# A change to a kernel

A Trainium2 kernel in Tile. Each change is traced through the code before it is run; then its result is given, and at the end why.

## The reference

~~~python
import jax, jax.numpy as jnp
from jax import lax
import numpy as np
D_MODEL = 2048
BATCH = 1
SEQ = 512
DEPTH = 1
HEAD_DIM = 128
N_HEADS_A = D_MODEL // 256
N_KV_A = max(1, N_HEADS_A // 4)
N_HEADS_B = D_MODEL // 256
GRID_W = 64
NA_ROWS = 8
NA_COLS = 16
Q_BLOCK = 128
ROPE_THETA = 10000.0
ROPE_AXIS_DIM = HEAD_DIM // 2
D_FF = -(-(8 * D_MODEL) // (3 * 256)) * 256
NORM_EPS = 1e-6
IN_SPLITS = (
    N_HEADS_A * HEAD_DIM,
    N_KV_A * HEAD_DIM,
    N_KV_A * HEAD_DIM,
    N_HEADS_B * HEAD_DIM,
    N_HEADS_B * HEAD_DIM,
    N_HEADS_B * HEAD_DIM,
    D_MODEL,
    D_MODEL,
)
D_IN = sum(IN_SPLITS)
kernel_name = "hybrid_gqa_natten_gated_encoder_block"
def rms_norm(x, w):
    xf = x.astype(jnp.float32)
    y = xf * lax.rsqrt(jnp.mean(xf * xf, axis=-1, keepdims=True) + NORM_EPS)
    return (y * w.astype(jnp.float32)).astype(x.dtype)
def axial_rope_tables(S):
    t = jnp.arange(S, dtype=jnp.int32)
    row = (t // GRID_W).astype(jnp.float32)
    col = (t % GRID_W).astype(jnp.float32)
    inv = ROPE_THETA ** (-jnp.arange(0, ROPE_AXIS_DIM, 2, dtype=jnp.float32) / ROPE_AXIS_DIM)
    ang = jnp.concatenate([row[:, None] * inv[None], col[:, None] * inv[None]], axis=-1)
    return jnp.cos(ang), jnp.sin(ang)
def apply_rope(x, cos, sin):
    xf = x.astype(jnp.float32).reshape(*x.shape[:-1], HEAD_DIM // 2, 2)
    x0, x1 = xf[..., 0], xf[..., 1]
    c = cos[None, :, None, :]
    s = sin[None, :, None, :]
    out = jnp.stack([x0 * c - x1 * s, x0 * s + x1 * c], axis=-1)
    return out.reshape(x.shape).astype(x.dtype)
def global_gqa(q, k, v):
    B, S, HQ, hd = q.shape
    KVH = k.shape[2]
    G = HQ // KVH
    nb = S // Q_BLOCK
    scale = hd ** -0.5
    qb = q.reshape(B, nb, Q_BLOCK, KVH, G, hd).transpose(1, 0, 2, 3, 4, 5)
    def one_block(qblk):
        s = jnp.einsum('bqkgd,bskd->bkgqs', qblk, k).astype(jnp.float32) * scale
        p = jax.nn.softmax(s, axis=-1).astype(v.dtype)
        return jnp.einsum('bkgqs,bskd->bqkgd', p, v)
    o = lax.map(one_block, qb)
    return o.transpose(1, 0, 2, 3, 4, 5).reshape(B, S, HQ * hd)
def neighbourhood_attention(q, k, v, rpb):
    B, S, H, hd = q.shape
    rows = S // GRID_W
    kr = min(NA_ROWS, rows)
    nk = kr * NA_COLS
    nb = S // Q_BLOCK
    scale = hd ** -0.5
    t = jnp.arange(S, dtype=jnp.int32)
    r = t // GRID_W
    col = t % GRID_W
    rs = jnp.clip(r - kr // 2, 0, rows - kr)
    cs = jnp.clip(col - NA_COLS // 2, 0, GRID_W - NA_COLS)
    key_r = rs[:, None, None] + jnp.arange(kr, dtype=jnp.int32)[None, :, None]
    key_c = cs[:, None, None] + jnp.arange(NA_COLS, dtype=jnp.int32)[None, None, :]
    shape3 = (S, kr, NA_COLS)
    idx = (key_r * GRID_W + key_c).reshape(nb, Q_BLOCK, nk)
    rel_r = jnp.broadcast_to(key_r - r[:, None, None] + (NA_ROWS - 1), shape3).reshape(nb, Q_BLOCK, nk)
    rel_c = jnp.broadcast_to(key_c - col[:, None, None] + (NA_COLS - 1), shape3).reshape(nb, Q_BLOCK, nk)
    qb = q.reshape(B, nb, Q_BLOCK, H, hd).transpose(1, 0, 2, 3, 4)
    def one_block(args):
        qblk, ib, rr, rc = args
        kb = k[:, ib]
        vb = v[:, ib]
        bias = rpb[:, rr, rc].astype(jnp.float32)
        s = jnp.einsum('bqhd,bqnhd->bhqn', qblk, kb).astype(jnp.float32) * scale + bias[None]
        p = jax.nn.softmax(s, axis=-1).astype(v.dtype)
        return jnp.einsum('bhqn,bqnhd->bqhd', p, vb)
    o = lax.map(one_block, (qb, idx, rel_r, rel_c))
    return o.transpose(1, 0, 2, 3, 4).reshape(B, S, H * hd)
def setup_inputs(seed: int = 0) -> dict:
    key = jax.random.key(seed)
    ks = jax.random.split(key, 20)
    f32 = jnp.float32
    D = D_MODEL
    def w(k, shape, fan_in):
        return jax.random.normal(k, shape, f32) * (fan_in ** -0.5)
    def gain(k, shape):
        return 1.0 + 0.05 * jax.random.normal(k, shape, f32)
    return {
        "x": jax.random.normal(ks[0], (BATCH, SEQ, D), f32),
        "c": jax.random.normal(ks[1], (BATCH, D), f32),
        "w_ada": w(ks[2], (DEPTH, D, 6 * D), D) * 0.5,
        "b_ada": 0.02 * jax.random.normal(ks[3], (DEPTH, 6 * D), f32),
        "norm1_w": gain(ks[4], (DEPTH, D)),
        "w_in": w(ks[5], (DEPTH, D, D_IN), D),
        "q_norm_w": gain(ks[6], (DEPTH, HEAD_DIM)),
        "k_norm_w": gain(ks[7], (DEPTH, HEAD_DIM)),
        "nat_rpb": 0.1 * jax.random.normal(ks[8], (DEPTH, N_HEADS_B, 2 * NA_ROWS - 1, 2 * NA_COLS - 1), f32),
        "w_oa": w(ks[9], (DEPTH, N_HEADS_A * HEAD_DIM, D), N_HEADS_A * HEAD_DIM),
        "w_ob": w(ks[10], (DEPTH, N_HEADS_B * HEAD_DIM, D), N_HEADS_B * HEAD_DIM),
        "w_out": w(ks[11], (DEPTH, D, D), D),
        "norm2_w": gain(ks[12], (DEPTH, D)),
        "w_ffn_gate": w(ks[13], (DEPTH, D, D_FF), D),
        "w_ffn_up": w(ks[14], (DEPTH, D, D_FF), D),
        "w_ffn_down": w(ks[15], (DEPTH, D_FF, D), D_FF),
        "final_w": gain(ks[16], (D,)),
    }
def reference(x, c, w_ada, b_ada, norm1_w, w_in, q_norm_w, k_norm_w, nat_rpb,
              w_oa, w_ob, w_out, norm2_w, w_ffn_gate, w_ffn_up, w_ffn_down, final_w):
    B, S, D = x.shape
    cos, sin = axial_rope_tables(S)
    offs = np.cumsum(IN_SPLITS)[:-1].tolist()
    c_act = jax.nn.silu(c)
    for l in range(DEPTH):
        mod = c_act @ w_ada[l] + b_ada[l]
        sh1, sc1, g1, sh2, sc2, g2 = [m[:, None, :] for m in jnp.split(mod, 6, axis=-1)]
        h = rms_norm(x, norm1_w[l]) * (1.0 + sc1) + sh1
        proj = h @ w_in[l]
        qa, ka, va, qb, kb, vb, ga, gb = jnp.split(proj, offs, axis=-1)
        qa = qa.reshape(B, S, N_HEADS_A, HEAD_DIM)
        ka = ka.reshape(B, S, N_KV_A, HEAD_DIM)
        va = va.reshape(B, S, N_KV_A, HEAD_DIM)
        qa = apply_rope(rms_norm(qa, q_norm_w[l]), cos, sin)
        ka = apply_rope(rms_norm(ka, k_norm_w[l]), cos, sin)
        ya = global_gqa(qa, ka, va)
        yb = neighbourhood_attention(
            qb.reshape(B, S, N_HEADS_B, HEAD_DIM),
            kb.reshape(B, S, N_HEADS_B, HEAD_DIM),
            vb.reshape(B, S, N_HEADS_B, HEAD_DIM),
            nat_rpb[l])
        merged = jax.nn.sigmoid(ga) * (ya @ w_oa[l]) + jax.nn.sigmoid(gb) * (yb @ w_ob[l])
        x = x + g1 * (merged @ w_out[l])
        h2 = rms_norm(x, norm2_w[l]) * (1.0 + sc2) + sh2
        ff = (jax.nn.silu(h2 @ w_ffn_gate[l]) * (h2 @ w_ffn_up[l])) @ w_ffn_down[l]
        x = x + g2 * ff
    return rms_norm(x, final_w)
_drawn_inputs = setup_inputs
def setup_inputs(seed=0):
    import zlib
    import numpy as np
    out = dict(_drawn_inputs(seed))
    spreads = {}
    factors = {'b_ada': 3.074,
     'norm1_w': 8.0,
     'q_norm_w': 8.0,
     'k_norm_w': 8.0,
     'nat_rpb': 8.0,
     'norm2_w': 3.782}
    for name, (base, spread) in spreads.items():
        noise = np.random.default_rng([zlib.crc32(name.encode()), seed]).standard_normal(out[name].shape)
        drawn = base * np.exp(spread * noise) if base else spread * noise
        out[name] = __import__('jax').numpy.asarray(drawn.astype(out[name].dtype))
    for name, factor in factors.items():
        out[name] = (out[name] * factor).astype(out[name].dtype)
    return out
~~~

## The kernel

This version passes the check below. Parts that the changes do not touch are left out, as marked.

~~~python
import collections
import contextlib
import functools
import itertools
from contextlib import ExitStack
import numpy as np
import concourse.bass as bass
import concourse.tile as tile
from concourse import mybir
from concourse._compat import with_exitstack
from concourse.masks import make_identity
F32 = mybir.dt.float32
# ... lines 13 to 18 left out
D = 2048
T = 512
NT = T // P
# ... lines 22 to 56 left out
def moving_columns(w, *parts):
    w = w.copy()
    for rows, cols in parts:
        w[rows, cols] = streams_apart(w[rows, cols])
# ... lines 61 to 84 left out
def encoder_block(ctx: ExitStack, tc, xp, xT, c, ada1_w, ada2_w, b_ada, norm1_w, w_in, q_norm_w, k_norm_w, bias,
# ... lines 86 to 99 left out
    def more_buffers(raw, whl):
        wbufs["more"] = {"raw": raw, "whl": whl}
        taken.update({t: -1 - taken[t] for t in ("raw", "whl")})
# ... lines 103 to 113 left out
    dram = ctx.enter_context(tc.tile_pool(name="dram", bufs=1, space=bass.MemoryType.DRAM))
# ... lines 115 to 132 left out
        return ap.rearrange("p (h e i) -> p h i e", e=2, i=n // 2)
    def in_turn(o, n=256):
        return o.rearrange("p (h i e) -> p h i e", e=2, i=n // 2)
    def apart(o, n=256):
        return o.rearrange("p (h i e) -> p h e i", e=2, i=n // 2)
    def mm3(o, lh, ll, rh, rl, start, stop, n=0, **kw):
        if n:
            o, rh, rl = in_turn(o, n), streams(rh, n), streams(rl, n)
        nc.tensor.matmul(o, lh, rh, start=start, stop=False, **kw)
        nc.tensor.matmul(o, lh, rl, start=False, stop=False, **kw)
        nc.tensor.matmul(o, ll, rh, start=False, stop=stop, **kw)
    def unit(w, k0, nk, c0, ncol):
        raw = raw_tile()
        r3 = raw[:, :nk * ncol].rearrange("p (k n) -> p k n", k=nk)
        nc.sync.dma_start(r3, w[k0 * P:(k0 + nk) * P, c0:c0 + ncol].rearrange("(k p) n -> p k n", p=P))
        return raw[:, :nk * ncol], r3
    def wsplit(w, k0, nk, c0, ncol, eng=V):
        raw, _ = unit(w, k0, nk, c0, ncol)
        hi, lo = wtiles()
        split(hi[:, :nk * ncol], lo[:, :nk * ncol], raw, eng)
        v = lambda t: t[:, :nk * ncol].rearrange("p (k n) -> p k n", k=nk)
        return v(hi), v(lo)
    bg = []
    later = []
    soon = []
# ... lines 158 to 164 stand in the diff
    def pump():
        due = [f for n, f in soon if n <= 0]
        soon[:] = [(n - 1, f) for n, f in soon if n > 0]
        for f in due:
            f()
        if later:
            later.pop(0)()
        advance(bg)
        slot()
    def finish():
# ... lines 175 to 181 stand in the diff
            pump()
    def advance(work):
        if work:
            try:
                next(work[0])
            except StopIteration:
                work.pop(0)
                advance(work)
    def form1(ws, c0, g, xs, banks, evac):
        nk = 8 // g
        n = len(xs)
        for k0 in range(0, n, nk):
            m = min(nk, n - k0)
            for w, bs in zip(ws, banks):
                hi, lo = wsplit(w, k0, m, c0, g * P)
                for kk in range(m):
                    xh, xl = xs[k0 + kk]
                    for j in range(g):
                        sl = slice(j * P, (j + 1) * P)
                        mm3(bs[j], hi[:, kk, sl], lo[:, kk, sl], xh, xl, k0 + kk == 0, k0 + kk == n - 1, 256)
                    if kk == m // 2 - 1:
                        slot()
                pump()
        for wi, bs in enumerate(banks):
# ... lines 206 to 248 left out
    p_x = tc.alloc_tile_pool(name="p_x", bufs=1, side="right")
# ... lines 250 to 256 left out
    silu = p_x.tile([P, 1], F32, name="silu")
    S.activation(silu, ones[:, 0:1], AF.Silu)
    zero = lambda: p_x.tile([P, 1], F32, tag="zero", name="zero", bufs=1)
# ... lines 260 to 276 left out
    mod = {"pool": None, "queue": nc.gpsimd, "next": 0, "end": 112}
    fetched = collections.deque()
    behind = tc.keep_in_program_order
    def fetch():
        while mod["pool"] and len(fetched) < 3 and mod["next"] < mod["end"]:
            n = mod["next"]
            w = mod["pool"].tile([P, 1024], F32, tag="mw", name="mw", bufs=3)
            mod["queue"].dma_start(w, ada2_w[n * P:(n + 1) * P, :])
            fetched.append(w)
            mod["next"] += 1
# ... lines 287 to 291 left out
    def ada_acc(bias, done):
        acc = mod["pool"].tile([P, 1024], F32, tag="acc", name="acc", bufs=mod["accs"])
# ... lines 294 to 296 left out
        for k in range(KT):
            fetch()
            part = fetched.popleft()
# ... lines 300 to 309 left out
    def row_sum(acc, q, tag, dst, then=None):
        hl = [mod["pool"].tile([P, 512], F32R, tag="acc" + t, name="acc" + t, bufs=1) for t in "hl"]
        split(*hl, acc[:, q * 512:(q + 1) * 512], pin=behind)
        soon.append((2, lambda: row_products(hl, tag, dst, then)))
    def row_products(hl, tag, dst, then):
# ... lines 315 to 323 left out
        soon.append((2, keep))
    def ada_mod(k0, to):
        halves = [dram.tile([1, 512], F32, name=f"md{k0}{q}") for q in range(2)]
        def columns():
# ... lines 328 to 330 left out
            soon.append((2, lambda: ada_done(y, k0, 4, *to)))
        def done(acc):
            soon.append((1, functools.partial(row_sum, acc, 0, "Y", halves[0])))
            soon.append((4, functools.partial(row_sum, acc, 1, "Y", halves[1], lambda: soon.append((1, columns)))))
        return ada_acc(None, done)
    def ada_gate(col, dst):
        return ada_acc(col, lambda acc: soon.extend((1 + q, functools.partial(row_sum, acc, q, "YT"[q], dst[q]))
                                                    for q in range(2)))
    def rows(dst, src):
        for q in range(4):
            nc.gpsimd.dma_start(dst[:, q * 512:(q + 1) * 512], src[q].partition_broadcast(P).rearrange("p o d -> p (o d)"))
    p_h = tc.alloc_tile_pool(name="p_h", bufs=1, side="left")
    p_q = tc.alloc_tile_pool(name="p_q", bufs=1, side="left")
    st = lambda dt: p_q.tile([P, 512], dt, tag="st", name="st", bufs=2 * NT)
    q_acc = [st(F32) for _ in range(NT)]
    rp = p_q.tile([P, NT, 2, HD], F32, name="rp")
    g_acc = [p_x.tile([P, T], F32, name=f"g_acc{j}") for j in range(12)]
    xnT = [p_h.tile([P, T], F32, tag=f"h{k}l", name=f"xnT{k}") for k in range(KT)]
    sums = [p_x.tile([P, T], F32, name=f"sq_sum{e}") for e in range(2)]
    addends = list(sums)
    for k in range(KT):
# ... lines 352 to 355 left out
        sq = p_x.tile([P, T], F32, tag="sq", name="sq", bufs=5)
# ... lines 357 to 362 left out
        else:
            addends.append(sq)
# ... lines 365 to 368 left out
    call = p_x.tile([P, D], F32, name="call")
    upper = []
    for q in range(4):
# ... lines 372 to 376 left out
        else:
            upper.append((call[:, q * 512:(q + 1) * 512], cb))
# ... lines 379 to 388 left out
    def token_rstd():
        with tc.high_priority():
# ... lines 391 to 397 left out
            r = rsqrt_mean(ssq[:, :NT], D, NT, *(p_x.tile([P, 24], F32, tag=t, name=t, bufs=1) for t in ("first", "second")))
            rb = bank(next(turn))
            for i in range(NT):
                rows_spread[:] = [wide(rb, r[:, i:i + 1], i)]
            rw = p_x.tile([P, T], F32, name="rw")
            spread.append(S.activation(rw, rb, AF.Copy))
# ... lines 404 to 410 left out
    def ada1_part(k, j, y):
        raw = p_x.tile([P, D], F32, tag="raw", name="raw", bufs=3)
# ... lines 413 to 429 left out
    def features(k0, k1):
        with tc.high_priority():
            for k in range(k0, k1):
# ... lines 433 to 435 left out
                hT.append(pair(p_h, f"h{k}", T, 1))
# ... lines 437 to 443 left out
    def ada1_halves(j):
        half = D // 2
        raw = p_x.tile([P, D], F32, tag="raw", name="raw", bufs=3)
# ... lines 447 to 457 left out
        with tc.high_priority():
            with tc.issue_after((scaled(0) if j else rest).ins), tc.issue_after(rest.ins):
                V.scalar_tensor_tensor(raw[:, half:half + P], o, 1.0, ident, op0=ALU.mult, op1=ALU.mult, accum_out=y[:, 1:2])
            if j == 0:
                V.tensor_add(y[:, 0:1], y[:, 0:1], y[:, 1:2])
                first_scale.append(V.tensor_scalar(s1[:, 0:1], y[:, 0:1], n1[:, 0:1], sn[:, 0:1], op0=ALU.mult, op1=ALU.add))
            else:
                first_scale.append(V.scalar_tensor_tensor(t1[:, 0:1], y[:, 0:1], b_sh1[:, 0:1], y[:, 1:2], op0=ALU.add,
# ... lines 466 to 471 left out
    for k1 in range(1, KT + 1):
# ... lines 473 to 486 left out
        if k1 == KT:
            kv = []
            for i in range(NT):
                kv.append(st(F32))
                S.activation(kv[i], kv_b[i], AF.Copy)
        for c0, accs, ends in GROUPS:
            if k1 not in ends:
                continue
            a0 = ends[ends.index(k1) - 1]
            ws = {}
            for k in range(a0, k1, 2):
                m = min(2, k1 - k)
                hi, lo = wsplit(w_in, k, m, c0, 512)
                ws.update({k + e: (hi[:, e], lo[:, e]) for e in range(m)})
            for i, acc in enumerate(accs):
                sl = slice(i * P, (i + 1) * P)
                b = bank(next(turn))
                for k in range(a0, k1):
                    (wh, wl), (hh, hl) = ws[k], hT[k]
                    if accs is q_acc:
                        mm3(b, hh[:, sl], hl[:, sl], wh, wl, k == a0, k == k1 - 1, 256)
                    else:
                        mm3(b, wh[:, sl], wl[:, sl], hh, hl, k == a0, k == k1 - 1, 256)
                if a0 == 0:
                    S.activation(acc, b, AF.Copy)
                else:
                    V.tensor_add(acc, acc, b)
        if k1 < KT:
# ... lines 515 to 521 stand in the diff
            o = aside.tile([P, T], F32, tag="go", name="go")
            S.activation(o, b, AF.Sigmoid)
            nc.scalar.dma_start(dst[j], o)
        return evac
    def gates(dst, base, j0, j1):
        for j in range(j0, j1, 2):
            form1([w_in], base + j * P, 2, hT, [[bank("mm"), bank("mm")]], keep_gate(dst[j:]))
    def half(t, n=2):
        return t.rearrange("p (a q n) -> p a q n", q=2, n=256) if n == 2 else t.rearrange("p (q n) -> p q n", q=2)
    ORDER = (1, 2, 3, 5, 6, 7, 4)
    LATE = (1, 5, 6, 7, 4, 2, 3)
    HALVES = (1,), (2, 3), (5, 6), (7, 4)
    BANK = {1: "mm", 2: "mm", 3: "mm", 5: "mm", 6: "S", 7: "S", 4: "Y"}
    FIRST = {1: "S", 2: "S", 3: "Y", 5: "T", 6: "mm", 7: "mm", 4: "mm"}
    def stirred(b):
        for o in range(0, 4 * P, P):
            last = behind(nc.tensor.transpose(b[:, o:o + P], ident, ident))
        stir_last.append(last.ins)
    stir_last = []
    def after_stir():
        return tc.issue_after(stir_last.pop()) if stir_last else contextlib.nullcontext()
    def form_pool(name, side):
        return tc.alloc_tile_pool(name=name, bufs=1, side=side, reuse_waits="tile")
    def split7(parts, tiles, kinds):
        d = {}
# ... lines 547 to 552 left out
    def wforms(w, k0, c0, turned=False, late=False):
        rt = []
        for a in range(2):
            raw, r3 = unit(w, k0 + 2 * a, 2, c0, 512)
            rt.append((raw, r3[:, :, :256], r3[:, :, 256:]))
# ... lines 558 to 584 left out
    def xforms(pool, s, sa, sb):
# ... lines 586 to 591 left out
        if s == 1:
            put_off.append(late_split)
# ... lines 594 to 598 left out
        d.update({r: tuple(blk(h, n) for h in x56) for n, r in enumerate((5, 6))})
# ... lines 600 to 645 left out
    p_a = tc.alloc_tile_pool(name="p_a", bufs=1, side="right")
# ... lines 647 to 655 left out
    def norm_rope(src, nh, i, r, w, dst):
# ... lines 657 to 659 left out
        a, b, rot = (p_a.tile([P, 512], F32, tag="rt", name="rt", bufs=3) for _ in range(3))
# ... lines 661 to 672 left out
    kT = pair(p_a, "k", 2 * T, 1)
    def rstds(srcs, nh):
        ssq = small.tile([P, 16], F32, tag="ssq16", name="ssq16")[:, :NT * nh]
        for i, src in enumerate(srcs):
            head_ssq(src, nh, ssq[:, nh * i:nh * i + nh])
        r = rsqrt_mean(ssq, HD, NT * nh)
        return [r[:, nh * i:nh * i + nh] for i in range(NT)]
    def normed(srcs, nh, w, dst):
        rs = rstds(srcs, nh)
        for i, r in enumerate(rs):
            norm_rope(srcs[i], nh, i, r, w, dst)
            yield
    def values():
        for i in range(NT):
            v = st(F32R)
            vA.append((v[:, :256], v[:, 256:]))
            split(*vA[i], kv[i][:, 256:])
            if i % 2:
                yield
    vA = []
    q = pair(p_a, "q", 4 * T, 1)
    bg.extend([normed(kv, 2, nw["k"], kT), normed(q_acc, 4, nw["q"], q), values()])
    q1 = [st(F32) for _ in range(NT)]
    p_w = tc.alloc_tile_pool(name="p_w0", bufs=1, side="right")
    mod.update(pool=p_w, end=16, accs=1)
# ... lines 698 to 704 stand in the diff
        o = aside.tile([P, T], F32, tag="y", name="yo")
        S.activation(o.rearrange("p (h e i) -> p h e i", e=2, i=P), apart(yb), AF.Copy)
        nc.scalar.dma_start(y_d[h], o)
    def softmax(pool, src, scale, w, bufs=2):
        mx = small.tile([P, 1], F32, tag="mx", name="mx")
        V.reduce_max(mx, src, axis=AX.X)
        V.tensor_scalar(mx, mx, -scale, None, op0=ALU.mult)
        e = pool.tile([P, 512], F32, tag="e", name="e", bufs=bufs)[:, :w]
        sm = small.tile([P, 1], F32, tag="sm", name="sm")
        S.activation(e.rearrange("p (e i) -> p e i", e=2), src.rearrange("p (i e) -> p e i", e=2), AF.Exp, bias=mx, scale=scale,
                     accum_out=sm)
        rs = small.tile([P, 1], F32, tag="rs", name="rs")
        V.reciprocal(rs, sm)
        V.tensor_scalar(e, e, rs, None, op0=ALU.mult)
        return e
    def att_a(h, q, j, kv):
        kh, kl = (t[:, kv * T:(kv + 1) * T] for t in kT)
        vs = slice(kv * HD, (kv + 1) * HD)
        pts = []
        for i in range(NT):
            if i % 2 == 0:
                pts.append(pair(p_a, "pt", 2 * T, 3))
            sl = slice(j * T + i * P, j * T + (i + 1) * P)
            sc = bank("S")
            mm3(sc, q[0][:, sl], q[1][:, sl], kh, kl, True, True, T)
            e = softmax(p_a, sc, SCALE, T)
            tp = bank("T")
            for k in range(NT):
                nc.tensor.transpose(tp[:, k * P:(k + 1) * P], e[:, k * P:(k + 1) * P], ident)
            hi, lo = (t.rearrange("p (k q) -> p k q", k=NT)[:, :, i % 2 * P:(i % 2 + 1) * P] for t in pts[-1])
            split(hi, lo, tp.rearrange("p (k q) -> p k q", k=NT))
        yb = bank("Y")
        for n, pt in enumerate(pts):
            ys = yb[:, n * 256:(n + 1) * 256]
            for k in range(NT):
                ks = slice(k * 256, (k + 1) * 256)
                mm3(ys, vA[k][0][:, vs], vA[k][1][:, vs], pt[0][:, ks], pt[1][:, ks], k == 0, k == NT - 1, 256)
        keep_y(h, yb)
    for h in range(4):
        att_a(h, q, h, 0)
# ... lines 745 to 759 stand in the diff
    class Cut:
        def __init__(self, tiles, t):
            self.tiles, self.t0 = tiles, t * 256
        def __getitem__(self, ix):
            c = ix[2] if len(ix) > 2 else slice(0, 256)
            return self.tiles[ix[1]][:, self.t0 + c.start:self.t0 + c.stop]
    hs, whole = [], []
    def whole_features(s):
        if s == 0:
            p_o.append(tc.alloc_tile_pool(name="p_o", bufs=1, side="right", reuse_waits="tile"))
        f = (p_o[0].tile([P, 2048], F32, tag="c", name="hc", bufs=1) if s != 1 else
             p_o[0].tile([P, 2048 + 64], F32, tag="whl", name="hw", bufs=1)[:, :2048])
        for k in range(4):
            V.tensor_add(f[:, k * 512:(k + 1) * 512], *hT[4 * s + k])
        whole.append(f)
    def feature_forms(s):
        v = whole[s].rearrange("p (a q t n) -> p a q t n", a=2, q=2, t=2)
        a11, a21, a12, a22 = v[:, 0, :, 0], v[:, 0, :, 1], v[:, 1, :, 0], v[:, 1, :, 1]
        sa = p_o[0].tile([P, 1024], F32, tag="ta", name="sa", bufs=2)
        sb = p_o[0].tile([P, 1024], F32, tag="tb", name="sb", bufs=1)
        (sa0, sa1), (sb0, sb1) = ([t[:, i * 512:(i + 1) * 512].rearrange("p (q n) -> p q n", q=2) for i in range(2)] for t in (sa, sb))
        V.tensor_add(sa0, a21, a22)
        V.tensor_sub(sa1, sa0, a11)
        V.tensor_sub(sb0, a11, a21)
# ... lines 784 to 791 left out
        hs.append(d)
    wf, ff = (lambda n, f=f: functools.partial(f, n) for f in (whole_features, feature_forms))
    FORMS = [None, None, wf(0), wf(1), ff(0), wf(2), ff(1), ff(2), wf(3), ff(3)]
    later.extend(f or (lambda: None) for f in FORMS)
# ... lines 796 to 801 left out
    def gates7(n):
        c = []
        def dst():
            c.append(result())
# ... lines 806 to 820 left out
    wq.release()
    wq = None
    more_buffers(0, 0)
    p_w = tc.alloc_tile_pool(name="p_w", bufs=1, side="right")
    mod.update(pool=p_w, end=80, accs=2)
    mods.extend(ada_mod(k, (s2, b_sc2, n2, t2, b_sh2)) for k in range(4, KT, 4))
    g1_d, g2_d = ([dram.tile([1, 512], F32, name=f"g{n}d{q}") for q in range(4)] for n in (1, 2))
    mods.extend(ada_gate(c * D + q * 512, dst[q:]) for c, dst in ((2, g1_d), (5, g2_d)) for q in (0, 2))
    fetch()
    p_b = tc.alloc_tile_pool(name="p_b", bufs=1, side="right")
    def att_b(h, q, k, v, vs):
        bm = p_b.tile([P, 512], F32, tag="bm", name="bm", bufs=2)
# ... lines 833 to 838 left out
        pt = pair(p_b, "pt", 1024, 2)
        for gs, b2, o in (((1, 2), inner, 512), ((0, 3), edge, 0)):
# ... lines 841 to 844 left out
            s = p_b.tile([P, 512], F32, tag="sb", name="sb", bufs=2)
# ... lines 846 to 850 left out
            e = p_b.tile([P, 512], F32, tag="e", name="e", bufs=3)
# ... lines 852 to 854 left out
                             accum_out=sm[:, n:n + 1])
            V.reciprocal(rs, sm)
            for n in range(2):
                V.tensor_scalar(e[:, n * 256:(n + 1) * 256], e[:, n * 256:(n + 1) * 256], rs[:, n:n + 1], None, op0=ALU.mult)
            tp = bank("T")
            for j, at in enumerate((0, 1, 2, 3) if o else (2, 3, 1, 0)):
                nc.tensor.transpose(tp[:, j * P:(j + 1) * P], e[:, at * P:(at + 1) * P], ident)
            split(*(t[:, o:o + 512] for t in pt), tp)
            slot()
        yb = bank("Y")
        for n, (kk, at, to) in enumerate(((1, slice(5, 7), slice(2, 4)), (0, slice(3, 5), slice(1, 3)),
                                          (2, slice(0, 8, 7), slice(0, 4, 3)), (3, slice(1, 3), slice(0, 2)))):
            mm3(by(yb)[:, to], v[kk][0][:, vs], v[kk][1][:, vs], *(by(t)[:, at] for t in pt), n == 0, n == NT - 1,
                skip_group_check=True)
        o = aside.tile([P, T], F32, tag="y", name="yo")
        for to, src in ((o[:, :320], yb[:, 192:]), (o[:, 320:], yb[:, :192])):
            S.activation(to, src, AF.Copy)
        nc.scalar.dma_start(y_d[8 + h], o)
    def tokens_split(hi, lo, b):
        e_i = lambda t: t.rearrange("p (h e i) -> p h e i", e=2, i=P)
        split(e_i(hi), e_i(lo), apart(b))
    def queries(hi, lo, b):
        tokens_split(hi[:, 64:], lo[:, 64:], b)
        for t in (hi, lo):
            S.activation(t[:, :64], t[:, T:], AF.Copy)
# ... lines 880 to 886 stand in the diff
        form1([w_in], QB + h0 * HD, 2, hT, [[bank("mm"), bank("mm")]], lambda w, j, b: queries(*qs[j], b))
        form1([w_in], KB + h0 * HD, 2, hT, [[bank("mm"), bank("mm")]], lambda w, j, b: tokens_split(*ks[j], b))
        if hp % 2 == 0:
            v = [pair(p_b, "v", 512, NT) for _ in range(NT)]
            for i in range(0, NT, 2):
                vr = raw_tile("vr")
                nc.sync.dma_start(vr.rearrange("p (i n) -> p i n", i=2), v_d[hh][:, i:i + 2])
                for e in range(2):
# ... lines 895 to 907 stand in the diff
    class Tokens:
        def __init__(self, t):
            self.t = t
        def __getitem__(self, ix):
            t, c = divmod(ix[1].start // P, 2)
            return self.t[:, t, c * P:(c + 1) * P]
    def gated(src, dst):
        def evac(w, j, b):
            g = io.tile([P, T], F32, tag="io", name="g")
            nc.sync.dma_start(g, src[j])
            if any(src[j] is t for t in sg_a[:12]):
                S.activation(g, g, AF.Sigmoid)
            V.tensor_mul(dst(j), g, b)
        return evac
    turn = itertools.cycle(("mm", "mm", "S"))
    later.extend([lambda: None] * 3 + [lambda h=h: attended(yT[h], 8 + h, raw_tile("yr")[:, :T]) for h in range(8)])
# ... lines 924 to 932 stand in the diff
    pace["rate"] = 0.6
    mx, mT = [], []
    for j in range(0, KT, 2):
        o = [p_y.tile([P, T], F32, tag="o", name="o", bufs=4) for _ in range(2)]
        tag = next(turn)
        form1([w_ob], j * P, 2, yT, [[bank(tag), bank(tag)]], gated(sg_b[j:], lambda e: o[e]))
        for e in range(2):
            V.tensor_add(o[e], o[e], oa[j // 2][:, e * 512:(e + 1) * 512])
        mx.append(pair(p_m, f"m{j // 2}", 1024, 1))
        for e in range(2):
            mT.append(tuple(Tokens(half(t)[:, :, e]) for t in mx[-1]))
            (mh, ml), o3 = (t.t for t in mT[-1]), o[e].rearrange("p (t n) -> p t n", t=2)
            if j + 2 < KT:
                split(mh, ml, o3)
# ... lines 947 to 955 stand in the diff
    wq = tc.alloc_tile_pool(name="wq", bufs=1, side="right", reuse_waits="tile")
    x2_d = dram.tile([T, D], F32, name="x2d")
    mod["queue"] = nc.sync
    p_r = tc.alloc_tile_pool(name="p_r", bufs=1, side="right", reuse_waits="tile")
    gate = p_r.tile([P, D], F32, name="gate1")
    xc = {cc: p_r.tile([P, NT, 512], F32, tag=f"x{cc}", name=f"x{cc}") for cc in (3, 2)}
    xn = [None, None, xc[2], p_r.tile([P, NT, 512], F32, tag="n3", name="n3")]
    xc.update({cc: p_r.tile([P, NT, 512], F32, tag=f"x{cc}", name=f"x{cc}") for cc in (0, 1)})
    xn[:2] = xc[0], xc[1]
    sq2 = [small.tile([P, 4], F32, tag=f"sq{i}", name=f"sq{i}", bufs=1) for i in range(NT)]
    x3d = xp.rearrange("(i p) d -> p i d", p=P)
    def load_x(cc):
        if cc == 0:
            rows(gate, g1_d)
        nc.sync.dma_start(xc[cc], x3d[:, :, cc * 512:(cc + 1) * 512])
    for cc in range(4):
        later.extend([lambda: None] * (2 if cc == 0 else 3))
        later.append(functools.partial(load_x, cc))
    def residual(cc, g, ssq, eng, x, keep=None):
        cs = slice(cc * 512, (cc + 1) * 512)
        def evac(i, b):
            o = io.tile([P, 512], F32, tag="io", name="ro")
            V.tensor_mul(o, b, g[:, cs])
            eng.tensor_add(x(i, cc), x(i, cc), o)
            if ssq:
                square(x(i, cc), ssq[i][:, cc:cc + 1])
            if keep is not None:
                t0 = i // 2 * 256 + i % 2
                nc.sync.dma_start(keep[t0:t0 + 255:2, cs], x(i, cc))
        return evac
    def w_out_pass(cc, tiles):
        tags = ("mm", "mm", "S", "S") if cc == 0 else ("mm",) * NT
        form2(w_out, cc * 512, mT, lambda i, b: residual(cc, gate, sq2, V if cc == 3 and i % 2 else G,
                                                         lambda i, cc: xc[cc][:, i], x2_d)(i, b), tiles=tiles, tags=tags)
    def norm(tiles):
        for i in tiles:
            r = row_rstd(sq2[i])
            for cc in (2, 3, 0, 1) if i >= 2 else range(4):
                if (i + cc) % 2:
                    S.activation(xn[cc][:, i], xc[cc][:, i], AF.Copy, scale=r)
                else:
                    V.tensor_scalar(xn[cc][:, i], xc[cc][:, i], r, None, op0=ALU.mult)
    turn = itertools.cycle("SST")
    def feature(s, a, t):
        return xn[s][:, 2 * t:2 * t + 2, 2 * a * P:(2 * a + 2) * P].rearrange("p c (q n) -> p q c n", q=2)
    def quarter(h, t):
        return h[:, t * 512:(t + 1) * 512].rearrange("p (q c n) -> p q c n", q=2, c=2)
    def h2_part(s, a, t):
        tp = bank(next(turn))
        for q in range(2):
            for c in range(2):
                o = (2 * q + c) * P
                nc.tensor.transpose(tp[:, o:o + P], xn[s][:, 2 * t + c, (2 * a + q) * P:(2 * a + q + 1) * P], ident)
        for q in range(2):
            k = 4 * s + 2 * a + q
            S.activation(feature(s, a, t)[:, q], tp[:, q * 256:(q + 1) * 256].rearrange("p (c n) -> p c n", c=2),
                         AF.Identity, scale=s2[:, k:k + 1], bias=t2[:, k:k + 1])
        split(*(quarter(h, t) for h in mx[2 * s + a]), feature(s, a, t))
    def first_half():
        for _ in range(4):
            yield
        for s in range(4):
            for a in range(2):
                h2_part(s, a, 0)
                yield
    for cc in range(2):
        w_out_pass(cc, range(NT))
# ... lines 1023 to 1038 stand in the diff
    FU = FT // 4
    f_x = {s: form_pool(f"f{s}", "left") for s in (2, 3)}
    hx = {}
    ff_d = [dram.tile([P, 2048], F32, name=f"ffd{n}") for n in range(FU)]
    parts = [(s, a) for s in (2, 3, 0, 1) for a in range(2)]
    banks = [bank("mm") for _ in range(4)]
    w0 = {}
    def first_products(s, e, t, first, last):
        if (s, e) not in w0:
            w0[s, e] = wsplit(w_gate, 4 * s + 2 * e, 2, 0, 512)
        hi, lo = w0[s, e]
        xh, xl = (half(h)[:, t] for h in mx[2 * s + e])
        for q in range(2):
            for f in range(4):
                fs = slice(f * P, (f + 1) * P)
                mm3(banks[f][:, t * 256:(t + 1) * 256], hi[:, q, fs], lo[:, q, fs], xh[:, q], xl[:, q],
                    first and q == 0, last and q == 1, 256, skip_group_check=True)
    for s in range(SU):
        for e in range(2):
            first_products(s, e, 0, (s, e) == (0, 0), False)
            if s >= 2:
                h2_part(*parts.pop(0), 1)
    for k in [k for k in w0 if k[0] < 2]:
        del w0[k]
    for s in (2, 3, 0, 1):
        for e in range(2):
            first_products(s, e, 1, False, (s, e) == (1, 1))
            if parts:
                h2_part(*parts.pop(0), 1)
                if not parts:
                    dummy = small.tile([P, 1], F32, tag="ssq", name="silu")
# ... lines 1070 to 1076 stand in the diff
            c_p = form_pool("c", "right")
        hx[s] = xforms(f_x[s], s, *(sums[s] if s < 2 else xsums(s)))
    cn = itertools.count()
    def c_tile(dt=F32, name="c"):
        n = next(cn) % 3
        c = (c_p if n else ca).tile([P, 2048], dt, tag=f"c{n}", name=name, bufs=1)
        return c, c.rearrange("p (a t q n) -> p a t q n", a=2, t=2, q=2)
    early = {}
    def ff_pair(unit_, a, hl, queue=nc.gpsimd, pin=lambda ins: ins):
        raw = raw_tile("ffr")
        queue.dma_start(raw, ff_d[unit_][:, a * 1024:(a + 1) * 1024])
        split(*hl, raw, pin=pin)
        return hl
    def first_pairs():
        early[0] = ff_pair(0, 0, [wq.tile([P, 1024], F32R, tag="ta", name=f"e0{t}", bufs=2) for t in "hl"], nc.sync)
        e1, _ = c_tile(F32R, "e1")
        early[1] = ff_pair(0, 1, [e1[:, :1024], e1[:, 1024:]], nc.sync)
    for n in range(FU):
        cs = []
        for w in (w_gate, w_up):
            c, v = c_tile()
            cs.append(c)
            if n == 0 and w is w_gate:
                for f in range(4):
                    S.activation(v[:, f // 2, :, f % 2], banks[f].rearrange("p (t n) -> p t n", t=2), AF.Silu)
# ... lines 1102 to 1116 left out
    for p in (c_p, f_x[1], f_x[0], ca, f_x[3], f_x[2], p_m):
        p.release()
    p_s = form_pool("p_s", "left")
    p_e = form_pool("p_e", "right")
    p_s.tile([P, 16], F32, name="s_edge")
    slots = [[p_s.tile([P, n], F32R, tag=f"s{j}{n}", name=f"s{j}") for n in (4096, 3072)] for j in range(2)]
    areas = [p_s.tile([P, 4096 + 64], F32R, tag=f"a{j}", name=f"a{j}") for j in (1, 0)][::-1]
    slots.append([p_e.tile([P, n + 64], F32R, tag=f"s2{n}", name="s2")[:, 16:16 + n] for n in (3072, 4096)][::-1])
    acc_d = [dram.tile([P, NT, 512], F32, name=f"accd{cc}") for cc in range(4)]
    def acc_tile():
        return p_e.tile([P, NT, 512], F32, tag="acc", name="acc", bufs=2)
# ... lines 1128 to 1168 left out
    def down_group(cc, ss, cl, acc, behind, lead=(), stir=None, late=False, after_lead=False):
# ... lines 1170 to 1237 left out
    for cc in range(4):
# ... lines 1239 to 1242 left out
        if cc == 0:
            xs.pairs.pop(0)
            xs.pairs.pop(1)
            bg.extend(sforms(j, 2 + j) for j in range(3))
# ... lines 1247 to 1249 left out
    def spare(cc):
        def behind(u):
            if cc < 2 and u == 3:
                ahead[8][cc] = ff_pair(8, cc, place(1, cc, 0))
            if cc == 3 and u < 4:
                bg.append(sforms(u - 2, u + 4))
        return behind
    cl = {5: {a: ff_pair(5, a, place(0, a, 0)) for a in range(2)}}
    for cc in range(4):
        acc = acc_tile()
        nc.gpsimd.dma_start(acc, acc_d[cc])
        down_group(cc, (2, 3, 4), cl, acc, spare(cc), stir=None if cc else 2, late=cc > 0)
        nc.gpsimd.dma_start(acc_d[cc], acc)
    f0 = 40
    xr = p_e.tile([P, 3072 + 64], F32, tag="s23072", name="xr")
    xo = [xr[:, :2048].rearrange("p (i n) -> p i n", i=NT)]
    fl = p_e.tile([P, 4096 + 64], F32R, tag="s24096", name="fl")
# ... lines 1267 to 1275 left out
    def late(cc):
        def behind(u):
# ... lines 1278 to 1280 left out
            if cc == 1 and u > 7:
                a = u - 8
                xl_pairs.append(ff_pair(10, a, [fl[:, a * 2048 + e * 1024:a * 2048 + (e + 1) * 1024] for e in range(2)],
                                        pin=tc.keep_in_program_order))
            if u == 7 and due:
                due.pop()()
            if cc == 3 and u == 6:
                xa = p_s.tile([P, 2, NT, 512], F32, tag="s04096", name="xa")
                xb = p_s.tile([P, NT, 512], F32, tag="s03072", name="xb")
                x2.extend((xa[:, 0], xa[:, 1], xb))
            if cc == 3 and u == 7:
                x2.append(p_s.tile([P, NT, 512], F32, tag="s13072", name="xd"))
                gf = p_s.tile([P, 2, D], F32, tag="s14096", name="gf")
                wide2.extend((gf[:, 0], gf[:, 1]))
                rows(wide2[0], g2_d)
# ... lines 1296 to 1305 left out
    due = []
# ... lines 1307 to 1321 left out
    for cc in range(4):
        acc = acc_tile()
        nc.gpsimd.dma_start(acc, acc_d[cc])
        down_group(cc, (6, 7), cl, acc, late(cc), () if cc else (8, 9), late=cc > 1,
                   after_lead=cc == 1)
        due.append(functools.partial(gated_sum, cc, acc))
    due.pop()()
    g2, fw = wide2
    xs = [tuple(Tokens(half(t)[:, :, q]) for t in xl_pairs[a]) for a in range(2) for q in range(2)]
    for cc in range(2, 4):
        wt = p_s.tile([P, 4096 + 64], F32R, tag=f"a{3 - cc}", name=f"w{cc}")
# ... lines 1333 to 1348 left out
    for i in range(NT):
        sl = slice(i * P, (i + 1) * P)
        for cc in range(4):
            final = i == NT - 1 and cc == 3
            for h in range(1 + final):
                b = bank("mm" if (i or cc > 1) and not h else "S")
                hs = slice(h * 256, h * 256 + 256) if final else slice(0, 512)
                for k in range(4):
                    mm3(b[:, hs], xs[k][0][:, sl], xs[k][1][:, sl], *(t[:, hs] for t in wl[cc][k]), k == 0, k == 3,
                        hs.stop - hs.start)
                column(i, cc, b, hs.start, hs.stop - hs.start, last_sq[:, 0:1] if final and h else sq3[i][:, cc:cc + 1])
                if i == NT - 1:
                    V.tensor_mul(x2[cc][:, i, hs], x2[cc][:, i, hs], fw[:, cc * 512 + hs.start:cc * 512 + hs.stop])
        if i < NT - 1:
            r = row_rstd(sq3[i])
            for cc in range(4):
                cs = slice(cc * 512, (cc + 1) * 512)
                V.scalar_tensor_tensor(x2[cc][:, i], x2[cc][:, i], r, fw[:, cs], op0=ALU.mult, op1=ALU.mult)
                (nc.scalar if cc % 2 else nc.sync).dma_start(out[i * P:(i + 1) * P, cs], x2[cc][:, i])
            continue
        with tc.high_priority():
            V.reduce_sum(last_sq[:, 1:2], sq3[i], axis=AX.X)
            V.tensor_scalar(last_sq[:, 1:2], last_sq[:, 1:2], 1.0 / D, EPS, op0=ALU.mult, op1=ALU.add)
            ms = small.tile([P, 24], F32, tag="ms", name="ms")[:, :1]
            V.scalar_tensor_tensor(ms, last_sq[:, 0:1], 1.0 / D, last_sq[:, 1:2], op0=ALU.mult, op1=ALU.add)
            r = inverse_root(ms)
        for cc in (1, 3, 0, 2):
            if cc == 1:
                S.activation(x2[cc][:, i], x2[cc][:, i], AF.Copy, scale=r)
# ... lines 1378 to 1386 stand in the diff
    wp.release()
def kernel(x, c, w_ada, b_ada, norm1_w, w_in, q_norm_w, k_norm_w, nat_rpb, w_oa, w_ob, w_out, norm2_w,
           w_ffn_gate, w_ffn_up, w_ffn_down, final_w):
    import concourse.bacc as bacc
    from concourse.bass_utils import run_bass_kernel_spmd
    f = np.ascontiguousarray
    arrays = {
        "xp": f(token_order(np.asarray(x)[0])[MERGED]), "xT": f(token_order(np.asarray(x)[0]).T), "c": f(c),
        "ada1_w": ada_columns(np.asarray(w_ada)[0]), "ada2_w": mod_columns(np.asarray(w_ada)[0]), "b_ada": f(b_ada),
        "norm1_w": f(norm1_w),
        "w_in": moving_columns(np.asarray(w_in)[0], (slice(D), slice(QA, QB)), (slice(D), slice(VB, GA))), "q_norm_w": f(q_norm_w), "k_norm_w": f(k_norm_w),
        "bias": window_bias(np.asarray(nat_rpb)[0]),
        "w_oa": f(w_oa[0]), "w_ob": f(w_ob[0]), "w_out": streams_apart(np.asarray(w_out)[0]), "norm2_w": f(norm2_w),
        "w_gate": f(w_ffn_gate[0]), "w_up": f(w_ffn_up[0]), "w_down": moving_columns(np.asarray(w_ffn_down)[0], (slice(DFF - 4 * P), slice(D))), "final_w": f(final_w),
        "rope": rope_tables(),
    }
    nc = bacc.Bacc("TRN2", target_bir_lowering=False, num_devices=1, dynamic_dma_scratch_size=1024)
    aps = {n: nc.dram_tensor(f"in_{n}", a.shape, mybir.dt.from_np(a.dtype), kind="ExternalInput").ap()
           for n, a in arrays.items()}
    out = nc.dram_tensor("out_0", (T, D), F32, kind="ExternalOutput").ap()
    with tile.TileContext(nc) as tc:
        encoder_block(tc, **aps, out=out)
    r = run_bass_kernel_spmd(nc, [{f"in_{n}": a for n, a in arrays.items()}], core_ids=[0])
    return grid_order(np.asarray(r.results[0]["out_0"])[np.argsort(LAST)])[None]
~~~

## The check

Each version is built for the chip and then run in the instruction-level simulator with its race detector on. The run must end, and the outputs must be finite and agree with the reference within bounds. A version can fail by a data race, a semaphore race, a deadlock, NaN or inf, wrong values, a read of memory that it has not written, or a refusal by the build. The simulator fills memory that was never written with NaN and refuses most reads of bytes that still belong to an earlier tile. Tile gives a tile its slot at its first write; tiles of one tag take their slots in the order in which the code first writes them, while other ready work may be reordered; a deadlock over slots is found when the kernel is built.

## Change 1, to the kernel above

~~~diff
--- before.py
+++ after.py
@@ -158,7 +158,7 @@
     mods = []
     pace = {"rate": 0.0, "due": 0.0}
     def slot():
-        pace["due"] += pace["rate"]
+        pace["due"] = min(pace["due"] + pace["rate"], 1.5)
         if pace["due"] >= 1 and (fetched or mod["next"] < mod["end"]):
             pace["due"] -= 1
             advance(mods)
@@ -175,7 +175,6 @@
         while fetched or mod["next"] < mod["end"]:
             advance(mods)
         pace["rate"] = 0.0
-        print("L234 before flush()", mod["next"], len(soon), len(mods), pace, len(fetched))
         flush()
     def flush():
         while bg or soon:
@@ -515,7 +514,6 @@
             ada1(k1)
     for j in range(12):
         nc.sync.dma_start(sg_a[j], g_acc[j])
-    print("L626 before p_x.release()", mod["next"], len(soon), len(mods), pace, len(fetched))
     p_x.release()
     def keep_gate(dst):
         def evac(w, j, b):
@@ -698,7 +696,6 @@
     mods.append(ada_mod(0, (s2, b_sc2, n2, t2, b_sh2)))
     pace["rate"] = 0.45
     form2(w_in, QA + 512, hT, lambda i, b: S.activation(q1[i], b, AF.Copy))
-    print("L840 before flush()", mod["next"], len(soon), len(mods), pace, len(fetched))
     flush()
     y_d = [dram.tile([P, T], F32, name=f"y{h}") for h in range(16)]
     def keep_y(h, yb):
@@ -745,15 +742,11 @@
     q = pair(p_a, "q", 4 * T, 1)
     bg.append(normed(q1, 4, nw["q"], q))
     gates(sg_a, GA, 12, 16)
-    print("L892 before finish()", mod["next"], len(soon), len(mods), pace, len(fetched))
     finish()
     for h in range(4):
         att_a(4 + h, q, h, 1)
-    print("L895 before p_w.release()", mod["next"], len(soon), len(mods), pace, len(fetched))
     p_w.release()
-    print("L896 before p_a.release()", mod["next"], len(soon), len(mods), pace, len(fetched))
     p_a.release()
-    print("L897 before p_q.release()", mod["next"], len(soon), len(mods), pace, len(fetched))
     p_q.release()
     p_o = []
     quarters = lambda t: t.rearrange("p (a t q n) -> p a t q n", a=2, t=2, q=2)
@@ -880,7 +873,7 @@
     def attended(hl, h, yr):
         nc.sync.dma_start(yr, y_d[h])
         split(*hl, yr)
-    later.extend([lambda: None] * 4 + [lambda: pace.update(rate=0.6)])
+    later.extend([lambda: None] * 4 + [lambda: pace.update(rate=0.55)])
     for hp in range(4):
         hh, h0 = hp // 2, 2 * hp
         qs, ks = [pair(p_b, "q", T + 64, 3) for _ in range(2)], [pair(p_b, "k", T, 3) for _ in range(2)]
@@ -895,13 +888,11 @@
                     split(*v[i + e], vr[:, e * 512:(e + 1) * 512])
         for j in range(2):
             att_b(h0 + j, qs[j], ks[j], v, slice((hp % 2 * 2 + j) * HD, (hp % 2 * 2 + j + 1) * HD))
-    print("L1061 before p_b.release()", mod["next"], len(soon), len(mods), pace, len(fetched))
     p_b.release()
     p_y, p_ya = (tc.alloc_tile_pool(name=n, bufs=1, side="right", reuse_waits="tile") for n in ("p_y", "p_ya"))
     yT, ya = ([pair(p, f"y{k}", T, 1) for k in range(8)] for p in (p_y, p_ya))
     later.extend(lambda h=h: attended(ya[h], h, raw_tile("yr")[:, :T]) for h in range(8))
     gates(sg_b, GB, 4, 8)
-    print("L1066 before p_h.release()", mod["next"], len(soon), len(mods), pace, len(fetched))
     p_h.release()
     p_m = tc.alloc_tile_pool(name="p_m", bufs=1, side="left")
     oa = [p_m.tile([P, 1024], F32, tag=f"m{j}l", name=f"oa{j}", bufs=1) for j in range(8)]
@@ -924,9 +915,7 @@
     for j in range(0, KT, 2):
         tag = next(turn)
         form1([w_oa], j * P, 2, ya, [[bank(tag), bank(tag)]], gated(sg_a[j:], lambda e: oa[j // 2][:, e * 512:(e + 1) * 512]))
-    print("L1093 before finish()", mod["next"], len(soon), len(mods), pace, len(fetched))
     finish()
-    print("L1094 before p_ya.release()", mod["next"], len(soon), len(mods), pace, len(fetched))
     p_ya.release()
     p_w2 = tc.alloc_tile_pool(name="p_w2", bufs=1, side="left", reuse_waits="tile")
     mod.update(pool=p_w2, end=128)
@@ -947,9 +936,7 @@
             else:
                 V.tensor_copy(mh, o3)
                 V.tensor_sub(ml, o3, mh)
-    print("L1114 before p_y.release()", mod["next"], len(soon), len(mods), pace, len(fetched))
     p_y.release()
-    print("L1115 before p_w.release()", mod["next"], len(soon), len(mods), pace, len(fetched))
     p_w.release()
     aside.release()
     more_buffers(1, 2)
@@ -1023,16 +1010,13 @@
     pace["rate"] = 0.35
     for cc in (2, 3):
         w_out_pass(cc, (0, 1))
-    print("L1201 before finish()", mod["next"], len(soon), len(mods), pace, len(fetched))
     finish()
     norm((0, 1))
     bg.append(first_half())
     for cc in (2, 3):
         w_out_pass(cc, (2, 3))
-    print("L1206 before flush()", mod["next"], len(soon), len(mods), pace, len(fetched))
     flush()
     norm((2, 3))
-    print("L1208 before p_w2.release()", mod["next"], len(soon), len(mods), pace, len(fetched))
     p_w2.release()
     wbufs["at"] = 16
     SU = KT // 4
@@ -1070,7 +1054,6 @@
                     behind(S.activation(dummy, ones[:, 0:1], AF.Silu))
         if s not in f_x:
             sums = {0: xsums(0, raw_tile("sa"), raw_tile("sb")), 1: xsums(1)}
-            print("L1252 before p_r.release()", mod["next"], len(soon), len(mods), pace, len(fetched))
             p_r.release()
             ca = form_pool("ca", "right")
             f_x.update({n: form_pool(f"f{n}", "right") for n in (0, 1)})
@@ -1378,9 +1361,7 @@
             else:
                 V.tensor_scalar(x2[cc][:, i], x2[cc][:, i], r, None, op0=ALU.mult)
             (nc.scalar if cc == 1 else nc.sync).dma_start(out[i * P:(i + 1) * P, cc * 512:(cc + 1) * 512], x2[cc][:, i])
-    print("L1595 before p_s.release()", mod["next"], len(soon), len(mods), pace, len(fetched))
     p_s.release()
-    print("L1596 before p_e.release()", mod["next"], len(soon), len(mods), pace, len(fetched))
     p_e.release()
     wq.release()
     io.release()
~~~

### Trace

1. The hunks, in order.
   - `slot()`: `pace["due"]` is now clamped to 1.5. This touches only the Python bookkeeping that paces the `mods` generators.
   - Every `print(...)` hunk (in `finish`, and before `flush`, `finish` and the releases) removes text output only. No buffer, bank, semaphore or tag is touched.
   - `later.extend([lambda: None] * 4 + [lambda: pace.update(rate=0.55)])`: the rate in the second phase falls from 0.6 to 0.55.
   - No tile shape, pool, operand or engine is altered.

2. Do the removed prints carry a side effect? Their arguments are `mod["next"]`, `len(soon)`, `len(mods)`, `pace` and `len(fetched)`, which are all pure reads. No wait or instruction goes with them. Closed.

3. Can the slower pacing leave a pool released while `fetched` still holds its tiles? `finish()` runs `while fetched or mod["next"] < mod["end"]: advance(mods)` and then `flush()`. It does so before the first `p_w.release()`, before `mod.update(pool=p_w2, end=128)` and before `p_w2.release()`. `next` therefore reaches 16, 80 and 128 at those points at any rate. `slot()` does not advance when nothing is left, because it tests `fetched or mod["next"] < mod["end"]`. Closed by those conditions.

4. What does the clamp remove? In the old code `due` goes on growing after the work of a phase is finished, and `finish()` resets only `rate`, so the surplus is carried into the next phase. The second phase covers parts 16 to 80, which is 64 advances.
   - In `form1` with 16 features and g=2, nk is 4. That gives four rounds, each with one middle slot and one pump slot, so 8 slots.
   - The rate starts at the fifth pump, which is slot 10 of the first `hp`. That trip leaves 7 active slots plus 4 from two `att_b` calls, 11 in all.
   - Three more trips of 20 give 60, `gates(sg_b, GB, 4, 8)` gives 16, and the `w_oa` loop gives 8 × 4 = 32. The sum is 119.
   - At 0.6 this accrues 71.4, a surplus of about 7.4 over 64. At 0.55 it accrues 65.45, and the clamp holds the carry at 1.5 or less. Left-out lines of `att_b` could add slots, but they cannot raise the clamped carry.

5. Which read depends on phase-three progress before the next `finish()`? `load_x(0)` runs `rows(gate, g1_d)`, which reads all four `g1_d` tiles. The generators are `ada_mod` 4, 8, 12 and then `ada_gate` for `g1_d[0:2]`, which makes 64 parts to reach 80. The `ada_gate` for `g1_d[2:]` therefore uses parts 80 to 96, wholly in phase three, through its 16 advances.

6. When do those advances come in the new code? The `w_ob` loop sets `pace["rate"] = 0.6`. `yT` has 8 entries, so each `form1` has two rounds: 4 slots and 2 pumps. Eight calls give 32 slots and 16 pumps.
   - First trips, starting at the best case 1.5: slot 1 is clamped to 1.5, advances and leaves 0.5. Slot 2 reaches 1.1 and advances, leaving 0.1. Slot 3 is at 0.7. Slot 4 reaches 1.3 and advances.
   - The advances fall at slots 1, 2, 4, 6, 7, 9, 11, 12, 14, 16, 17, 19, 21, 22, 24 and 26.
   - The sixteenth is at slot 26, which is the slot of pump 13.

7. When is `g1_d[2]` written after that? `ada_gate` extends `soon` with `(1 + q, row_sum ...)`.
   - For q=0, pump 14 lowers the count to 0 and pump 15 runs `row_sum`, which appends `(2, row_products)`.
   - Pumps 16 and 17 lower that count, and pump 18 runs it. It appends `(2, keep)`.
   - Pumps 19 and 20 lower that, and pump 21 runs `keep`. For q=1 everything is one pump later, at pump 22.

   The body of `keep` is left out. It is the last deferred step of the chain that is handed `dst`, so the store into `dst` is placed there.

8. When does `load_x(0)` run? Is `later` empty when the `load_x` entries are added? The eight `ya` items meet 8 pumps in `gates`. The eleven items (three empty and eight `yT`) meet 16 pumps in the `w_oa` loop. So the list is empty before the `w_ob` loop. After that loop come two empty items and then `load_x(0)`, which is popped at the third pump of `w_out_pass`, pump 19 counted from the start of the `w_ob` loop. Pump 19 precedes pumps 21 and 22. The next `finish()` stands after the passes for `cc` in (2, 3), too late to help.

9. Does the earlier version meet this deadline? With 7.4 carried, every slot advances: after 16 slots due is 7.4 − 16 × 0.4 = 1.0. The sixteenth advance is at slot 16, pump 8, so `keep` runs at pumps 16 and 17, before pump 19. The passing code met the deadline through the surplus that the clamp discards.

10. Can the scheduler still put the store before the read? Tile's notes derive dependencies from the tile's access history in the order traced. A read traced first gets no dependency on a later store; the store instead would wait for the read. So `gate` is filled from DRAM tiles `g1_d[2]` and `g1_d[3]` that have no write before it. The DMA engines cannot mend this: the Trainium skill's DMA page says that ordering comes from a wait on the producer's completion semaphore, and here no producer precedes the read.

11. Do the other late consumers close? `rows(wide2[0], g2_d)` stands after the `finish()` that drains to 128. `s2` and `t2` come from `ada_mod` calls finished by the `finish()` that ends phase two. Both close.

12. The prints, pools and fetch counts close. The remaining fault is certain by the counted pumps: `rows(gate, g1_d)` is issued about two pumps before the stores of `g1_d[2]` and `g1_d[3]`. The reservation is the unseen bodies of `keep` and `form2`. The forecast is a read of DRAM that was never written, met before any NaN spreads to an output.

Verdict before the run: it reads memory that it has not written, or goes out of bounds (chance of passing: 14 in 100).

### Result

The version produced NaN or inf.

~~~text
NonfiniteError: g1d2_5910 has 65536 nan elements, 100%
~~~

## Trying a fix

Steps 5 to 10 found this fault. `g1d2` is `g1_d[2]`, and the 65536 NaN elements, 100%, are its unwritten 512 columns broadcast to 128 partitions by `rows(gate, g1_d)`. The repair must restore the deadline at its source, the pace of the first four `w_ob` trips.

~~~diff
--- before.py
+++ after.py
@@ -920,7 +920,7 @@
     p_w2 = tc.alloc_tile_pool(name="p_w2", bufs=1, side="left", reuse_waits="tile")
     mod.update(pool=p_w2, end=128)
-    pace["rate"] = 0.6
     mx, mT = [], []
     for j in range(0, KT, 2):
+        pace["rate"] = 1.0 if j < 8 else 0.6
         o = [p_y.tile([P, T], F32, tag="o", name="o", bufs=4) for _ in range(2)]
         tag = next(turn)
~~~

At rate 1.0 each of the first 16 slots advances once for any carry from 0 to 1.5. The sixteenth falls in pump 8, so the stores likely come at pumps 16 and 17, before `load_x(0)` at pump 19. The later 16 slots at 0.6 make about 26 advances in all, close to the passing version. No tile or space total changes. The left-out end of `ada_acc` may cost one more advance, which still fits. Chance of passing: 85 in 100.

The patched version passed the check.

The run confirms that this pace puts the stores of `g1_d` before the read; it does not confirm the pump numbers, which rest on left-out lines, and the patched version was not run on a chip. The patch cures the fault and keeps the clamp and the 0.55, but gives up the slower pace for four trips. "must restore the deadline at its source" is too strong: `rows(gate, g1_d)` could instead be deferred in `later`.

## Why change 1 failed

The deciding rule comes from Tile's tracing: a read depends only on writes already traced, so a deferred store has to leave `soon` before the deferred read leaves `later`. Nothing in the code ties the two lists together. Before the change only the surplus in `pace["due"]` kept them in order. A chip would be harmed, since `gate` would load stale DRAM.

The trace in hindsight. The forecast named the right fault, though the check reported it as NaN in `g1d2` and not as a read of unwritten memory. Steps 6 to 8 decided it and hold when recounted, as do the 119 slots and 71.4 against 65.45. Steps 7 and 8 rested on the left-out `keep`, on the left-out part of `ada_acc` likely calling `done` in the sixteenth advance, and on `form2` taking from `later` only through `pump()`; step 4 also took `later` to be empty before the rate change. The first message settles that `g1_d[2]` was read unwritten; it does not show `g1_d[3]`. In step 9 the 7.4 leaves out any carry from the first phase, which would only add margin; it also names only the clamp, although by step 4's own count the rate of 0.55 alone takes away 5.95 of the 7.4. No second fault showed: the patched version passed with both the clamp and the 0.55 in place.

To carry over. When a change limits or slows a pacing counter that drives deferred stores, recount, in pumps, the last store against the first deferred read of that tile, including surplus carried over from earlier phases.
